# A change to a kernel

A Trainium2 kernel in Tile for eight cores. Each change is traced through the code before it is run; then its result is given, and at the end why.

## The inputs

From the reference program:

~~~python
D_MODEL = 1024
BATCH = 1
SEQ = 256
DEPTH = 1
ATTN_GROUPS = ((128, 1), (512, 4), (2048, 16))
N_ATTN_GROUPS = len(ATTN_GROUPS)
ATTN_HEADS = 8
ATTN_HEAD_DIM = D_MODEL // 16
ATTN_GROUP_WIDTH = ATTN_HEADS * ATTN_HEAD_DIM
ATTN_QKV_WIDTH = N_ATTN_GROUPS * ATTN_GROUP_WIDTH
RET_HEADS = 4
RET_KEY_DIM = D_MODEL // 8
RET_VALUE_DIM = 2 * RET_KEY_DIM
RET_QK_WIDTH = RET_HEADS * RET_KEY_DIM
RET_V_WIDTH = RET_HEADS * RET_VALUE_DIM
RET_CHUNK = 128
N_BRANCHES = 2
IN_SPLITS = (ATTN_QKV_WIDTH, ATTN_QKV_WIDTH, ATTN_QKV_WIDTH,
             RET_QK_WIDTH, RET_QK_WIDTH, RET_V_WIDTH, RET_V_WIDTH,
             D_MODEL, D_MODEL)
IN_WIDTH = sum(IN_SPLITS)
N_EXPERT_GROUPS = 4
EXPERTS_PER_GROUP = 8
N_EXPERTS = N_EXPERT_GROUPS * EXPERTS_PER_GROUP
TOP_K_IN_GROUP = 2
EXPERT_FF = D_MODEL // 2
EPS = 1e-6
kernel_name = "hybrid_dilated_attn_retention_hmoe_block"
_drawn_inputs = setup_float32
def setup_float32(seed: int = 0) -> dict:
    key = jax.random.key(0)
    ks = jax.random.split(key, 16)
    f32 = jnp.float32
    nrm = lambda k, shape, fan_in: jax.random.normal(k, shape, f32) * (fan_in ** -0.5)
    gain = lambda k, shape: 1.0 + 0.01 * jax.random.normal(k, shape, f32)
    return {
        "x": jax.random.normal(ks[0], (BATCH, SEQ, D_MODEL), f32),
        "g_mix": gain(ks[1], (DEPTH, D_MODEL)),
        "w_in": nrm(ks[2], (DEPTH, D_MODEL, IN_WIDTH), D_MODEL),
        "w_attn_branch": nrm(ks[3], (DEPTH, ATTN_GROUP_WIDTH, D_MODEL), ATTN_GROUP_WIDTH),
        "w_ret_branch": nrm(ks[4], (DEPTH, RET_V_WIDTH, D_MODEL), RET_V_WIDTH),
        "w_out": nrm(ks[5], (DEPTH, D_MODEL, D_MODEL), D_MODEL),
        "g_ffn": gain(ks[6], (DEPTH, D_MODEL)),
        "w_group_router": nrm(ks[7], (DEPTH, D_MODEL, N_EXPERT_GROUPS), D_MODEL),
        "b_group_router": 0.01 * jax.random.normal(ks[8], (DEPTH, N_EXPERT_GROUPS), f32),
        "w_expert_router": nrm(ks[9], (DEPTH, D_MODEL, N_EXPERTS), D_MODEL),
        "b_expert_router": 0.01 * jax.random.normal(ks[10], (DEPTH, N_EXPERTS), f32),
        "w_gate": nrm(ks[11], (DEPTH, N_EXPERTS, D_MODEL, EXPERT_FF), D_MODEL),
        "w_up": nrm(ks[12], (DEPTH, N_EXPERTS, D_MODEL, EXPERT_FF), D_MODEL),
        "w_down": nrm(ks[13], (DEPTH, N_EXPERTS, EXPERT_FF, D_MODEL), EXPERT_FF),
        "g_final": gain(ks[14], (D_MODEL,)),
    }
def setup_float32(seed=0):
    import zlib
    import numpy as np
    out = dict(_drawn_inputs(seed))
    spreads = {}
    factors = {'b_group_router': 3.907, 'b_expert_router': 8.0, 'g_final': 33.124, 'g_ffn': 3.133}
    for name, (base, spread) in spreads.items():
        noise = np.random.default_rng([zlib.crc32(name.encode()), seed]).standard_normal(out[name].shape)
        drawn = base * np.exp(spread * noise) if base else spread * noise
        out[name] = __import__('jax').numpy.asarray(drawn.astype(out[name].dtype))
    for name, factor in factors.items():
        out[name] = (out[name] * factor).astype(out[name].dtype)
    return out
def setup_inputs():
    return {k: jnp.asarray(v).astype(jnp.bfloat16) for k, v in setup_float32(0).items()}
~~~

## The kernel

This version passes the check below.

~~~python
from contextlib import ExitStack
import numpy as np
import ml_dtypes
from concourse import mybir
import concourse.bass as bass
BF = mybir.dt.bfloat16
F32 = mybir.dt.float32
RG = [list(range(8))]
ALU = mybir.AluOpType
ACT = mybir.ActivationFunctionType
AX = mybir.AxisListType.X
SH = ("core_a", "core_b", "hbm")
EPS = 1e-6
LOAD_AHEAD_US = 2.3
def input_shard_spec():
    return {
        "w_attn_branch": (None, None, SH),
        "w_ret_branch": (None, None, SH),
        "w_out": (None, SH, None),
        "w_gate": (None, SH, None, None),
        "w_up": (None, SH, None, None),
        "w_down": (None, SH, None, None),
    }
def _consts():
    bf = ml_dtypes.bfloat16
    q = np.arange(128)[:, None]
    k = np.arange(128)[None, :]
    mb = np.zeros((8, 128, 3, 2, 128), np.float32)
    for h in range(8):
        slope = 2.0 ** (-(h + 1))
        for g, dil in enumerate((1, 16, 4)):
            for blk in range(2):
                d = q - k + (128 if blk == 0 else 0)
                ok = (d >= 0) & (d % dil == 0) & (d <= 128 * dil)
                mb[h, :, g, blk] = np.where(ok, -slope * d, -1e30)
    mb = mb.reshape(8, 128, 768).astype(bf)
    dt = np.zeros((4, 128, 2, 128), np.float32)
    j = np.arange(128)[:, None]
    i = np.arange(128)[None, :]
    for h in range(4):
        lg = np.log1p(-(2.0 ** (-5.0 - h)))
        dt[h, :, 0] = np.where(i >= j, np.exp(lg * np.maximum(i - j, 0)), 0.0)
        dt[h, :, 1] = np.exp(lg * (i + 128 - j))
    dt = (dt * 128.0 ** -0.5).reshape(4, 128, 256).astype(np.float32)
    ident = np.eye(128, dtype=np.float32)
    tri = (j <= i).astype(np.float32)
    sel = np.zeros((128, 2, 32), np.float32)
    for p in range(128):
        for b in range(2):
            sel[p, b, b * 16 + p % 16] = 1.0
    iota = np.broadcast_to(np.arange(1, 33, dtype=np.float32), (128, 32))
    quad = (np.arange(128)[:, None] % 32 == np.arange(128)[None, :] % 32).astype(np.float32)
    perm = np.zeros((128, 32), np.float32)
    for m in range(32):
        perm[2 * (m % 16) + m // 16, m] = 1.0
    cb = np.concatenate([ident, tri, sel.reshape(128, 64), iota, quad, perm], 1).astype(bf)
    return mb, dt, cb
def kernel(tc, ins, outs):
    nc = tc.nc
    out = outs[0]
    mb_np, dt_np, cb_np = _consts()
    mb_d = nc.inline_tensor(mb_np, name="mbias")
    dt_d = nc.inline_tensor(dt_np, name="decay")
    sc_np = np.where(np.arange(8)[:, None] < 3, 0.125, 1.0) * np.ones((8, 128))
    sc_d = nc.inline_tensor(sc_np.astype(np.float32), name="qscale")
    cb_d = nc.inline_tensor(cb_np, name="cbf")
    ps_mm = nc.tensor.matmul
    V, A, PE, GP = nc.vector, nc.scalar, nc.tensor, nc.gpsimd
    with tc.sbuf_pool(name="sb", bufs=1) as sb, tc.psum_pool(name="ps", bufs=1) as psp, ExitStack() as es:
        def b1(shape, dt=F32):
            return psp.tile(shape, dt, name="b1", tag="b1", bufs=4)
        def b2(shape, dt=F32):
            return psp.tile(shape, dt, name="b2", tag="b2", bufs=2)
        def T(shape, dt, name, tag=None):
            return sb.tile(shape, dt, name=name, tag=tag or name)
        def dep(i, on):
            tc.add_manual_dep(i.ins, on.ins.name, mybir.DependencyInfo(mybir.DependencyClass.Sync, mybir.DependencyReason.DATA), reason="dma order")
        x = T([128, 2, 1024], BF, "x")
        nc.sync.dma_start(out=x[:, 0], in_=ins["x"][0, 0:128, :])
        A.dma_start(out=x[:, 1], in_=ins["x"][0, 128:256, :])
        cb = T([128, 512], BF, "cb")
        A.dma_start(out=cb[:], in_=cb_d[:, :])
        ident = cb[:, 0:128]
        tri = cb[:, 128:256]
        selm = cb[:, 256:320].rearrange("p (b m) -> p b m", b=2)
        iota = cb[:, 320:352]
        quad = cb[:, 352:480]
        perm = cb[0:32, 480:512]
        gv = T([8, 128], BF, "gv")
        nc.sync.dma_start(out=gv[:], in_=ins["g_mix"][0].rearrange("(k p) -> k p", p=128))
        pid = nc.sync.partition_id()
        win = ins["w_in"][0].rearrange("(k p) c -> p k c", p=128)
        wt = T([128, 8, 512], BF, "wt")
        wv = T([128, 8, 320], BF, "wv")
        wrq = T([128, 8, 128], BF, "wrq")
        wrk = T([128, 8, 128], BF, "wrk")
        wgr = T([128, 8, 128], BF, "wgr")
        wga = T([128, 8, 128], BF, "wga")
        wgb = T([128, 8, 128], BF, "wgb")
        chain = []
        def big(dst, src, us):
            i = nc.sync.dma_start(out=dst, in_=src)
            ahead = 0.0
            for j, d in reversed(chain):
                if ahead >= LOAD_AHEAD_US:
                    dep(i, j)
                    break
                ahead += d
            chain.append((i, us))
        def ld(dst, off, n=64):
            big(dst, win[:, :, bass.ds(off, n)], n / 88 if n < 256 else n / 163)
        hd = pid * 64
        rh = (pid // 2) * 128
        for h in range(2):
            big(wt[:, 4 * h:4 * h + 4], win[:, 4 * h:4 * h + 4, bass.ds(pid * 512, 512)], 1.57)
        scl = T([128, 1], F32, "scl")
        nc.sync.dma_start(out=scl[:], in_=sc_d[bass.ds(pid, 1), :].rearrange("o p -> p o"))
        ld(wrq[:], rh + 4608, 128)
        ld(wrk[:], rh + 5120, 128)
        mbs = T([128, 768], BF, "mbs")
        big(mbs[:], mb_d[bass.ds(pid, 1), :, :].rearrange("o p c -> p (o c)"), 0.57)
        dts = T([128, 256], F32, "dts")
        big(dts[:], dt_d[bass.ds(pid // 2, 1), :, :].rearrange("o p c -> p (o c)"), 0.4)
        ld(wv[:, :, 64:320], rh * 2 + 5632, 256)
        ld(wv[:, :, 0:64], hd + 4096)
        ld(wgr[:], pid * 128 + 6656, 128)
        ld(wga[:], pid * 128 + 7680, 128)
        ld(wgb[:], pid * 128 + 8704, 128)
        wa = T([128, 4, 128], BF, "wa")
        big(wa[:], ins["w_attn_branch"][0].rearrange("(p t) n -> p t n", t=4), 0.36)
        wrb = T([128, 8, 128], BF, "wrb")
        big(wrb[:], ins["w_ret_branch"][0].rearrange("(p t) n -> p t n", t=8), 0.79)
        wrow = T([128, 1024], BF, "wrow")
        big(wrow[:], ins["w_out"][0], 0.79)
        xo = T([32, 1024], BF, "xo")
        gfin = T([128, 256], BF, "gfin")
        wr1 = T([128, 4, 8], BF, "wr1")
        wr2 = T([128, 4, 64], BF, "wr2")
        brow = T([32, 36], BF, "brow")
        gff = T([128, 256], BF, "gff")
        small = [(xo[:], ins["x"][0, bass.ds(pid * 32, 32), :])]
        for q in range(4):
            qs = slice(q * 32, (q + 1) * 32)
            cs = slice(q * 256, (q + 1) * 256)
            small.append((gff[qs], ins["g_ffn"][0:1, cs].broadcast_to([32, 256])))
        small += [(wr1[:], ins["w_group_router"][0].rearrange("(q p j) c -> p q (j c)", p=128, j=2)),
                  (wr2[:], ins["w_expert_router"][0].rearrange("(q p j) c -> p q (j c)", p=128, j=2)),
                  (brow[:, 0:4], ins["b_group_router"][0:1, :].broadcast_to([32, 4])),
                  (brow[:, 4:36], ins["b_expert_router"][0:1, :].broadcast_to([32, 32]))]
        for q in range(4):
            small.append((gfin[q * 32:(q + 1) * 32], ins["g_final"][q * 256:(q + 1) * 256].unsqueeze(0).broadcast_to([32, 256])))
        WG = T([128, 4, 8, 512], BF, "WG")
        WU = T([128, 4, 8, 512], BF, "WU")
        WD = T([128, 4, 4, 1024], BF, "WD")
        def bulk(dst, src):
            big(dst, src, 0.79)
            if small:
                o, n = small.pop(0)
                nc.sync.dma_start(out=o, in_=n)
        for W, nm in ((WG, "w_gate"), (WU, "w_up")):
            for h in range(4):
                for e in range(4):
                    src = ins[nm][0, e].rearrange("(k p) c -> p k c", p=128)
                    bulk(W[:, e, h * 2:(h + 1) * 2], src[:, h * 2:(h + 1) * 2])
        for q in range(4):
            for e in range(4):
                bulk(WD[:, e, :, q * 256:(q + 1) * 256], ins["w_down"][0, e, :, q * 256:(q + 1) * 256].rearrange("(k p) c -> p k c", p=128))
        es.enter_context(tc.manual_schedule(engines={mybir.EngineType.PE, mybir.EngineType.Activation, mybir.EngineType.DVE}))
        wz = T([128, 512], BF, "wz")
        V.memset(wz[:], 0.0)
        ones_b = T([128, 128], BF, "ones_b")
        V.memset(ones_b[:], 1.0)
        mhalf = T([128, 2], F32, "mhalf")
        GP.memset(mhalf[:], -0.5)
        def warm(n):
            w = b1([128, 512])
            for _ in range(n):
                ps_mm(w[:], lhsT=wz[:, 0:128], rhs=wz[:], start=True, stop=True)
        hT = T([128, 8, 256], BF, "hT")
        junk = T([128, 1024], BF, "junk")
        junk2 = T([128, 1024], BF, "junk2", "xn")
        ss = T([128, 2], F32, "ss")
        rstd = T([128, 2], F32, "rstd")
        def rms(ssum, r):
            n, w = r.shape
            GP.tensor_scalar(out=r, in0=ssum, scalar1=EPS, scalar2=None, op0=ALU.add)
            GP.tensor_tensor(out=r, in0=r, in1=mhalf[0:n, 0:w], op=ALU.pow)
        warm(14)
        A.activation(junk[:], x[:, 0], ACT.Square, scale=1.0 / 32, accum_out=ss[:, 0:1])
        V.scalar_tensor_tensor(out=junk2[:], in0=x[:, 1], scalar=1.0 / 1024, in1=x[:, 1], op0=ALU.mult, op1=ALU.mult, accum_out=ss[:, 1:2])
        gp = b1([128, 8], BF)
        PE.transpose(gp[:], gv[:], ident[0:8, 0:8])
        gT = T([128, 8], F32, "gT")
        V.tensor_copy(out=gT[:], in_=gp[:])
        rms(ss[:], rstd[:])
        dh = T([128, 2, 128], BF, "dh")
        dlo = T([128, 2, 128], BF, "dlo")
        for b in range(2):
            V.tensor_scalar(out=dh[:, b], in0=ident, scalar1=rstd[:, b:b + 1], scalar2=None, op0=ALU.mult)
            V.scalar_tensor_tensor(out=dlo[:, b], in0=ident, scalar=rstd[:, b:b + 1], in1=dh[:, b], op0=ALU.mult, op1=ALU.subtract)
        warm(4)
        for b in range(2):
            xp = b2([128, 8, 128])
            for k in range(8):
                ps_mm(xp[:, k], lhsT=x[:, b, k * 128:(k + 1) * 128], rhs=dh[:, b], start=True, stop=False)
                ps_mm(xp[:, k], lhsT=x[:, b, k * 128:(k + 1) * 128], rhs=dlo[:, b], start=False, stop=True)
            sl = slice(b * 128, (b + 1) * 128)
            V.tensor_tensor(out=hT[:, 0:4, sl], in0=xp[:, 0:4], in1=gT[:, 0:4].unsqueeze(2).broadcast_to([128, 4, 128]), op=ALU.mult)
            for k in range(4, 8):
                A.activation(hT[:, k, sl], xp[:, k], ACT.Copy, scale=gT[:, k:k + 1])
        identf = T([128, 128], F32, "identf")
        quadf = T([128, 128], F32, "quadf")
        V.tensor_copy(out=identf[:], in_=ident)
        V.tensor_copy(out=quadf[:], in_=quad)
        warm(4)
        def projT(wt):
            p = b1([128, 256])
            for k in range(8):
                ps_mm(p[:], lhsT=wt[:, k], rhs=hT[:, k], start=k == 0, stop=k == 7)
            return p
        rq = T([128, 256], BF, "rq")
        rk = T([128, 256], BF, "rk")
        vpid = nc.vector.partition_id()
        ath = T([64, 8, 256], BF, "ath")
        eva = T([128, 4, 256], BF, "eva")
        evr = T([128, 8, 256], BF, "evr")
        dsb = T([128, 2, 1024], BF, "dsb")
        h2 = T([128, 4, 2, 256], BF, "h2")
        gwa = T([128, 2, 32], BF, "gwa")
        rsb = [T([128, 2, 256], BF, f"rsb{q}") for q in range(4)]
        fin = T([128, 4, 2, 256], BF, "fin")
        dsts = [ath, eva, evr, dsb, h2, gwa] + rsb + [fin]
        cc = es.enter_context(tc.collective(replica_groups=RG, shared_outs=[t[:] for t in dsts], sems=len(dsts)))
        free = list(cc.sems)
        def gather(dst, src, pat):
            r = free.pop(0)
            inc = cc.remote_dma_broadcast_einops(dst, src, remote_sem=r, **pat)
            cc.wait_inc(r, inc, acquire=[dst])
        ats = T([64, 8, 256], BF, "ats")
        for m in range(4):
            p = b1([128, 256])
            for k in range(8):
                ps_mm(p[:], lhsT=wt[:, k, m * 128:(m + 1) * 128], rhs=hT[:, k], start=k == 0, stop=k == 7)
            if m % 2 == 0:
                for h in range(2):
                    A.activation(ats[:, 2 * m + h], p[h * 64:(h + 1) * 64], ACT.Copy, scale=scl[0:64])
            else:
                for h in range(2):
                    V.tensor_scalar(out=ats[:, 2 * m + h], in0=p[h * 64:(h + 1) * 64], scalar1=scl[0:64], scalar2=None, op0=ALU.mult)
        gather(ath[:], ats[:], dict(rearrange="R p S f -> S p R f"))
        va = T([128, 2, 320], BF, "va")
        vb = T([128, 2, 2, 64], BF, "vb")
        def vproj(b):
            p = b1([128, 320])
            for k in range(8):
                ps_mm(p[:], lhsT=hT[:, k, b * 128:(b + 1) * 128], rhs=wv[:, k], start=k == 0, stop=k == 7)
            A.copy(out=va[:, b], in_=p[:])
        A.copy(out=rq[:], in_=projT(wrq)[:])
        V.tensor_copy(out=rk[:], in_=projT(wrk)[:])
        vproj(0)
        AT0 = T([128, 256], BF, "AT0")
        AT1 = T([128, 128], BF, "AT1")
        at0 = b1([128, 256])
        at1 = b1([128, 128])
        ps_mm(at0[:], lhsT=rk[:, 0:128], rhs=rq[:], start=True, stop=True)
        ps_mm(at1[:], lhsT=rk[:, 128:256], rhs=rq[:, 128:256], start=True, stop=True)
        V.tensor_tensor(out=AT0[:], in0=at0[:], in1=dts[:], op=ALU.mult)
        V.tensor_tensor(out=AT1[:], in0=at1[:], in1=dts[:, 0:128], op=ALU.mult)
        oat = T([64, 256], BF, "oat")
        ort = T([128, 256], BF, "ort")
        mneg = T([128, 2], F32, "mneg")
        den = T([128, 2], F32, "den")
        rd = T([128, 2], F32, "rd")
        S = []
        for i in range(2):
            nk = 128 * (i + 1)
            S.append(b2([128, 3, 256]))
            for g in range(3):
                qq = ath[:, (0, 2, 1)[g]]
                kk = ath[:, (3, 5, 4)[g]]
                ps_mm(S[i][:, g, 0:nk], lhsT=qq[:, i * 128:(i + 1) * 128], rhs=kk[:, 0:nk], start=True, stop=False)
                ps_mm(S[i][:, g, 0:nk], lhsT=ident, rhs=mbs[:, g * 256 + 256 - nk:(g + 1) * 256], start=False, stop=True)
        P = [T([128, 3, 128 * (i + 1)], BF, f"P{i}") for i in range(2)]
        PT = [T([128, 3 * (i + 1), 128], BF, f"PT{i}") for i in range(2)]
        def soft(i):
            nk = 128 * (i + 1)
            V.tensor_reduce(out=mneg[:, i:i + 1], in_=S[i][:, :, 0:nk], axis=mybir.AxisListType.XY, op=ALU.max, negate=True)
            A.activation(P[i][:], S[i][:, :, 0:nk], ACT.Exp, bias=mneg[:, i:i + 1], accum_out=den[:, i:i + 1])
        def scale(i):
            V.reciprocal(out=rd[:, i:i + 1], in_=den[:, i:i + 1])
            V.tensor_scalar(out=P[i][:], in0=P[i][:], scalar1=rd[:, i:i + 1], scalar2=None, op0=ALU.mult)
        def ptr(i):
            pt = b1([128, 3 * (i + 1), 128], BF)
            for j in range(3 * (i + 1)):
                PE.transpose(pt[:, j], P[i][:].rearrange("p g (n c) -> p (g n) c", c=128)[:, j], ident)
            V.tensor_copy(out=PT[i][:], in_=pt[:])
        def oval(i):
            o = b1([64, 128])
            nb = 3 * (i + 1)
            for j in range(nb):
                g, kb = (0, 2, 1)[j // (i + 1)], j % (i + 1)
                ps_mm(o[:], lhsT=va[:, kb, 0:64] if g == 2 else vb[:, kb, g], rhs=PT[i][:, j], start=j == 0, stop=j == nb - 1)
            A.copy(out=oat[:, i * 128:(i + 1) * 128], in_=o[:])
        vt = b1([128, 2, 2, 64], BF)
        for g in range(2):
            for b in range(2):
                PE.transpose(vt[:, b, g], ath[:, 6 + g, b * 128:(b + 1) * 128], ident[0:64, 0:64])
        soft(0)
        soft(1)
        V.tensor_copy(out=vb[:], in_=vt[:])
        vproj(1)
        scale(0)
        scale(1)
        grp, sw, th = [], [], []
        for i in range(2):
            g_ = b1([128, 128])
            for k in range(8):
                ps_mm(g_[:], lhsT=hT[:, k, i * 128:(i + 1) * 128], rhs=wgr[:, k], start=k == 0, stop=k == 7)
            grp.append(g_)
            th.append(T([128, 128], F32, f"th{i}"))
            A.activation(th[i][:], g_[:], ACT.Tanh, scale=0.5)
        ptr(0)
        y = b2([128, 2, 512])
        ps_mm(y[:, 0, 0:256], lhsT=AT0[:, 0:128], rhs=va[:, 0, 64:320], start=True, stop=True)
        ps_mm(y[:, 1, 0:256], lhsT=AT0[:, 128:256], rhs=va[:, 0, 64:320], start=True, stop=False)
        ps_mm(y[:, 1, 0:256], lhsT=AT1[:], rhs=va[:, 1, 64:320], start=False, stop=True)
        st = T([128, 2, 6], F32, "st")
        mv = T([128, 2, 2], F32, "mv")
        rs_ = T([128, 2], F32, "rs_")
        ptr(1)
        for i in range(2):
            V.bn_stats(out=st[:, i], in_=y[:, i, 0:256])
            V.bn_aggr(out=mv[:, i], in_=st[:, i])
        rms(mv[:, :, 1], rs_[:])
        oval(0)
        oval(1)
        gather(eva[:], oat[:], dict(repeat="R (q t) f -> S (R q) t f", sizes=dict(t=4)))
        yn = T([128, 2, 128], F32, "yn")
        og = T([128, 2, 128], BF, "og")
        for i in range(2):
            sw.append(T([128, 128], F32, f"sw{i}"))
            V.scalar_tensor_tensor(out=sw[i][:], in0=th[i][:], scalar=1.0, in1=grp[i][:], op0=ALU.add, op1=ALU.mult)
        for i in range(2):
            V.tensor_scalar(out=yn[:, i], in0=y[:, i, bass.ds((vpid % 2) * 128, 128)], scalar1=mv[:, i, 0:1], scalar2=rs_[:, i:i + 1], op0=ALU.subtract, op1=ALU.mult)
            V.scalar_tensor_tensor(out=og[:, i], in0=yn[:, i], scalar=0.5, in1=sw[i][:], op0=ALU.mult, op1=ALU.mult)
        tha = T([128, 256], F32, "tha")
        thb = T([128, 256], F32, "thb")
        A.activation(tha[:], projT(wga)[:], ACT.Tanh, scale=0.5)
        otp = b1([128, 256], BF)
        for i in range(2):
            PE.transpose(otp[:, i * 128:(i + 1) * 128], og[:, i], ident)
        V.tensor_copy(out=ort[:], in_=otp[:])
        gather(evr[:], ort[:], dict(repeat="R (q t) f -> S (R q) t f", sizes=dict(t=8)))
        A.activation(thb[:], projT(wgb)[:], ACT.Tanh, scale=0.5)
        wrg = T([128, 4, 2, 36], F32, "wrg")
        warm(6)
        pa = b1([128, 256])
        pb = b1([128, 256])
        for r in range(4):
            ps_mm(pa[:], lhsT=wa[:, r], rhs=eva[:, r], start=r == 0, stop=r == 3)
        for r in range(8):
            ps_mm(pb[:], lhsT=wrb[:, r], rhs=evr[:, r], start=r == 0, stop=r == 7)
        m1 = T([128, 256], F32, "m1")
        m2 = T([128, 256], F32, "m2")
        mg = T([128, 256], BF, "mg")
        V.scalar_tensor_tensor(out=m1[:], in0=tha[:], scalar=1.0, in1=pa[:], op0=ALU.add, op1=ALU.mult)
        V.scalar_tensor_tensor(out=m2[:], in0=thb[:], scalar=1.0, in1=pb[:], op0=ALU.add, op1=ALU.mult)
        V.tensor_tensor(out=mg[:], in0=m1[:], in1=m2[:], op=ALU.add)
        dl = T([128, 2, 1024], BF, "dl", "xn")
        for b in range(2):
            for hf in range(2):
                p = b1([128, 512])
                ps_mm(p[:], lhsT=mg[:].rearrange("p (t b) -> p t b", b=2)[:, :, b], rhs=wrow[:, hf * 512:(hf + 1) * 512], start=True, stop=True)
                if hf == 0:
                    A.activation(dl[:, b, 0:512], p[:], ACT.Copy, scale=0.5)
                else:
                    V.tensor_scalar(out=dl[:, b, 512:1024], in0=p[:], scalar1=0.5, scalar2=None, op0=ALU.mult)
        gather(dsb[:], dl[:], dict(rearrange="R (S a) b c -> S (R a) b c"))
        V.tensor_copy(out=wrg[:, :, :, 0:4], in_=wr1[:].rearrange("p q (j c) -> p q j c", j=2))
        V.tensor_copy(out=wrg[:, :, :, 4:36], in_=wr2[:].rearrange("p q (j c) -> p q j c", j=2))
        warm(6)
        zd = b1([128, 256])
        for b in (2, 0, 1):
            for q in range(4):
                ps_mm(zd[q * 32:(q + 1) * 32, :], lhsT=perm if b == 2 else selm[:, b], rhs=(xo if b == 2 else dsb[:, b])[:, q * 256:(q + 1) * 256],
                      start=b == 2, stop=b == 1, tile_position=(0, q * 32), skip_group_check=True)
        x2 = T([128, 256], F32, "x2")
        ss2 = T([128, 1], F32, "ss2")
        rstd2 = T([128, 1], F32, "rstd2")
        h2o = T([128, 256], BF, "h2o")
        x2g = T([128, 256], F32, "x2g")
        A.activation(junk[:, 0:256], zd[:], ACT.Square, scale=1.0 / 32, accum_out=ss2[:])
        V.tensor_tensor(out=x2g[:], in0=zd[:], in1=gff[:], op=ALU.mult)
        sq = b1([128, 1])
        ps_mm(sq[:], lhsT=quadf[:], rhs=ss2[:], start=True, stop=True)
        V.tensor_scalar(out=rstd2[:], in0=sq[:], scalar1=EPS, scalar2=None, op0=ALU.add)
        xtp = b1([128, 2, 128])
        for j in range(2):
            PE.transpose(xtp[:, j], x2g[:].rearrange("p (c j) -> p c j", j=2)[:, :, j], identf[:])
        x2T = T([128, 2, 128], F32, "x2T", "wrq")
        V.tensor_copy(out=x2T[:], in_=xtp[:])
        A.copy(out=x2[:], in_=zd[:])
        GP.tensor_tensor(out=rstd2[:], in0=rstd2[:], in1=mhalf[:, 0:1], op=ALU.pow)
        V.tensor_scalar(out=h2o[:], in0=x2g[:], scalar1=rstd2[:], scalar2=None, op0=ALU.mult)
        gather(h2[:], h2o[:], dict(repeat="R (q b a) f -> S (R a) q b f", sizes=dict(q=4, b=2)))
        lgp = b1([32, 36])
        for j in range(2):
            for q in range(4):
                ps_mm(lgp[:], lhsT=x2T[:, j, q * 32:(q + 1) * 32], rhs=wrg[:, q, j], start=j + q == 0, stop=j + q == 4)
        z = b1([128, 256])
        for q in range(4):
            ps_mm(z[q * 32:(q + 1) * 32, :], lhsT=identf[:, q * 32:(q + 1) * 32], rhs=x2[:], start=True, stop=False,
                  tile_position=(0, q * 32), skip_group_check=True)
        warm(14)
        logit = T([32, 36], F32, "logit")
        V.scalar_tensor_tensor(out=logit[:], in0=lgp[:], scalar=rstd2[0:32], in1=brow[:], op0=ALU.mult, op1=ALU.add)
        gmx = T([32, 1], F32, "gmx")
        V.tensor_reduce(out=gmx[:], in_=logit[:, 0:4], axis=AX, op=ALU.max, negate=True)
        gex = T([32, 4], F32, "gex")
        gsum = T([32, 1], F32, "gsum")
        A.activation(gex[:], logit[:, 0:4], ACT.Exp, bias=gmx[:], accum_out=gsum[:])
        goff = T([32, 4], F32, "goff")
        V.tensor_scalar(out=goff[:], in0=logit[:, 0:4], scalar1=gmx[:], scalar2=0.0, op0=ALU.add, op1=ALU.is_lt)
        em = T([32, 32], F32, "em")
        V.scalar_tensor_tensor(out=em[:].rearrange("p (g e) -> p g e", g=4), in0=goff[:].unsqueeze(2).broadcast_to([32, 4, 8]), scalar=-1e30,
                               in1=logit[:, 4:36].rearrange("p (g e) -> p g e", g=4), op0=ALU.mult, op1=ALU.add)
        top = T([32, 8], F32, "top")
        V.max(out=top[:], in_=em[:])
        ntop = T([32, 1], F32, "ntop")
        V.tensor_scalar(out=ntop[:], in0=top[:, 0:1], scalar1=-1.0, scalar2=None, op0=ALU.mult)
        ex = T([32, 32], F32, "ex")
        A.activation(ex[:], em[:], ACT.Exp, bias=ntop[:])
        exs = T([32, 32], F32, "exs")
        esum = T([32, 1], F32, "esum")
        V.scalar_tensor_tensor(out=exs[:], in0=em[:], scalar=top[:, 1:2], in1=ex[:], op0=ALU.is_ge, op1=ALU.mult, accum_out=esum[:])
        gden = T([32, 1], F32, "gden")
        V.tensor_tensor(out=gden[:], in0=esum[:], in1=gsum[:], op=ALU.mult)
        V.reciprocal(out=gden[:], in_=gden[:])
        gw = T([32, 32], BF, "gw")
        V.tensor_scalar(out=gw[:], in0=exs[:], scalar1=gden[:], scalar2=None, op0=ALU.mult)
        gather(gwa[:], gw[:], dict(repeat="R (b a) c -> S (R a) b c", sizes=dict(b=2)))
        gwo = T([128, 2, 4], F32, "gwo")
        V.tensor_copy(out=gwo[:], in_=gwa[:, :, bass.ds(vpid * 4, 4)])
        selo = T([128, 2, 4], BF, "selo")
        V.tensor_scalar(out=selo[:], in0=gwo[:], scalar1=0.0, scalar2=None, op0=ALU.is_gt)
        pos = b1([128, 2, 4])
        ps_mm(pos[:, 0], lhsT=tri, rhs=selo[:, 0], start=True, stop=True)
        ps_mm(pos[:, 1], lhsT=ones_b[:], rhs=selo[:, 0], start=True, stop=False)
        ps_mm(pos[:, 1], lhsT=tri, rhs=selo[:, 1], start=False, stop=True)
        warm(2)
        posm = T([128, 2, 4], F32, "posm")
        V.tensor_tensor(out=posm[:], in0=pos[:], in1=selo[:], op=ALU.mult)
        disp = T([128, 2, 4, 32], BF, "disp")
        V.tensor_tensor(out=disp[:].rearrange("p b e s -> p (b e) s"), in0=iota.unsqueeze(1).broadcast_to([128, 8, 32]),
                        in1=posm[:].rearrange("p b e -> p (b e)").unsqueeze(2).broadcast_to([128, 8, 32]), op=ALU.is_equal)
        hs = T([128, 8, 128], BF, "hs", "wt")
        for hf in range(2):
            hp = b1([128, 4, 128])
            for k in range(4):
                kk = hf * 4 + k
                for b in range(2):
                    ps_mm(hp[:, k], lhsT=h2[:, kk // 2, b, (kk % 2) * 128:(kk % 2 + 1) * 128], rhs=disp[:, b].rearrange("p e s -> p (e s)"),
                          start=b == 0, stop=b == 1)
            (V.tensor_copy if hf == 0 else A.copy)(out=hs[:, hf * 4:(hf + 1) * 4], in_=hp[:])
        dG = T([128, 2, 4, 32], BF, "dG")
        for b in range(2):
            V.scalar_tensor_tensor(out=dG[:, b], in0=disp[:, b], scalar=0.5, in1=gwo[:, b].unsqueeze(2).broadcast_to([128, 4, 32]),
                                   op0=ALU.mult, op1=ALU.mult)
        dgp = b1([128, 2, 128], BF)
        for b in range(2):
            PE.transpose(dgp[:, b], dG[:, b].rearrange("p e s -> p (e s)"), ident)
        dGT = T([128, 2, 128], BF, "dGT")
        A.copy(out=dGT[:], in_=dgp[:])
        G = b1([128, 512])
        U = b1([128, 512])
        def up(o, W, sl):
            for k in range(8):
                for e in range(4):
                    ps_mm(o[e * 32:(e + 1) * 32], lhsT=hs[:, k, e * 32:(e + 1) * 32], rhs=W[:, e, k, sl], start=k == 0, stop=k == 7,
                          tile_position=(0, e * 32), skip_group_check=True)
        thg = T([128, 512], F32, "thg", "ats")
        hid = T([128, 512], BF, "hid", "x")
        up(G, WG, slice(0, 512))
        A.activation(thg[:], G[:], ACT.Tanh, scale=0.5)
        V.scalar_tensor_tensor(out=thg[:], in0=thg[:], scalar=1.0, in1=G[:], op0=ALU.add, op1=ALU.mult)
        up(U, WU, slice(0, 512))
        for h in range(2):
            sl = slice(h * 256, (h + 1) * 256)
            V.tensor_tensor(out=hid[:, sl], in0=thg[:, sl], in1=U[:, sl], op=ALU.mult)
        hdp = b1([128, 4, 128], BF)
        for k in range(4):
            PE.transpose(hdp[:, k], hid[:, k * 128:(k + 1) * 128], ident)
        hdT = T([128, 4, 128], BF, "hdT")
        V.tensor_copy(out=hdT[:], in_=hdp[:])
        ysb = [T([128, 2, 256], BF, f"ysb{q}", ("wga", "wgb", "wgr", "wrk")[q]) for q in range(4)]
        x3 = T([128, 256], F32, "x3")
        ssz = T([128, 1], F32, "ssz")
        def reduce(q):
            sl = slice(q * 32, (q + 1) * 32)
            for b in range(2):
                ps_mm(z[sl, :], lhsT=selm[:, b], rhs=rsb[q][:, b], start=False, stop=b == 1, tile_position=(0, q * 32), skip_group_check=True)
            A.activation(junk[sl, 0:256], z[sl], ACT.Square, scale=1.0 / 32, accum_out=ssz[sl])
            V.tensor_tensor(out=x3[sl], in0=z[sl], in1=gfin[sl], op=ALU.mult)
        for q in range(4):
            Y = b1([128, 256])
            for e in range(4):
                for k in range(4):
                    ps_mm(Y[e * 32:(e + 1) * 32, :], lhsT=hdT[:, k, e * 32:(e + 1) * 32], rhs=WD[:, e, k, q * 256:(q + 1) * 256],
                          start=k == 0, stop=k == 3, tile_position=(0, e * 32), skip_group_check=True)
            Ys = T([128, 256], BF, f"Ys{q}")
            A.copy(out=Ys[:], in_=Y[:])
            p = [b1([128, 256]), b2([128, 256])]
            for b in range(2):
                ps_mm(p[b][:], lhsT=dGT[:, b], rhs=Ys[:], start=True, stop=True)
            V.tensor_copy(out=ysb[q][:, 0], in_=p[0][:])
            A.copy(out=ysb[q][:, 1], in_=p[1][:])
            gather(rsb[q][:], ysb[q][:], dict(rearrange="R (S a) b c -> S (R a) b c"))
            if q > 0:
                reduce(q - 1)
        reduce(3)
        sz = b1([128, 1])
        rz = T([128, 1], F32, "rz")
        ps_mm(sz[:], lhsT=quadf[:], rhs=ssz[:], start=True, stop=True)
        V.tensor_scalar(out=rz[:], in0=sz[:], scalar1=EPS, scalar2=None, op0=ALU.add)
        GP.tensor_tensor(out=rz[:], in0=rz[:], in1=mhalf[:, 0:1], op=ALU.pow)
        fo = T([128, 256], BF, "fo")
        V.tensor_scalar(out=fo[:], in0=x3[:], scalar1=rz[:], scalar2=None, op0=ALU.mult)
        gather(fin[:], fo[:], dict(repeat="R (q b a) f -> S (R a) q b f", sizes=dict(q=4, b=2)))
        for b in range(2):
            (nc.sync, A)[b].dma_start(out=out[0].rearrange("(p b) (q f) -> b p q f", b=2, q=4)[b], in_=fin[:, :, b])
~~~

## The check

Each version is built for the chip and then run in the instruction-level simulator with its race detector on. The run must end, and the outputs must be finite and agree with the reference within bounds. A version can fail by a data race, a semaphore race, a deadlock, NaN or inf, wrong values, a read of memory that it has not written, or a refusal by the build. The simulator fills memory that was never written with NaN and refuses most reads of bytes that still belong to an earlier tile. Tile gives a tile its slot at its first write; tiles of one tag take their slots in the order in which the code first writes them, while other ready work may be reordered; a deadlock over slots is found when the kernel is built.

## Change 1, to the kernel above

~~~diff
--- before.py
+++ after.py
@@ -1,6 +1,5 @@
 from contextlib import ExitStack
 import numpy as np
-import ml_dtypes
 from concourse import mybir
 import concourse.bass as bass
 BF = mybir.dt.bfloat16
@@ -21,49 +20,16 @@
         "w_up": (None, SH, None, None),
         "w_down": (None, SH, None, None),
     }
-def _consts():
-    bf = ml_dtypes.bfloat16
-    q = np.arange(128)[:, None]
-    k = np.arange(128)[None, :]
-    mb = np.zeros((8, 128, 3, 2, 128), np.float32)
-    for h in range(8):
-        slope = 2.0 ** (-(h + 1))
-        for g, dil in enumerate((1, 16, 4)):
-            for blk in range(2):
-                d = q - k + (128 if blk == 0 else 0)
-                ok = (d >= 0) & (d % dil == 0) & (d <= 128 * dil)
-                mb[h, :, g, blk] = np.where(ok, -slope * d, -1e30)
-    mb = mb.reshape(8, 128, 768).astype(bf)
-    dt = np.zeros((4, 128, 2, 128), np.float32)
-    j = np.arange(128)[:, None]
-    i = np.arange(128)[None, :]
-    for h in range(4):
-        lg = np.log1p(-(2.0 ** (-5.0 - h)))
-        dt[h, :, 0] = np.where(i >= j, np.exp(lg * np.maximum(i - j, 0)), 0.0)
-        dt[h, :, 1] = np.exp(lg * (i + 128 - j))
-    dt = (dt * 128.0 ** -0.5).reshape(4, 128, 256).astype(np.float32)
-    ident = np.eye(128, dtype=np.float32)
-    tri = (j <= i).astype(np.float32)
-    sel = np.zeros((128, 2, 32), np.float32)
-    for p in range(128):
-        for b in range(2):
-            sel[p, b, b * 16 + p % 16] = 1.0
-    iota = np.broadcast_to(np.arange(1, 33, dtype=np.float32), (128, 32))
-    quad = (np.arange(128)[:, None] % 32 == np.arange(128)[None, :] % 32).astype(np.float32)
-    perm = np.zeros((128, 32), np.float32)
-    for m in range(32):
-        perm[2 * (m % 16) + m // 16, m] = 1.0
-    cb = np.concatenate([ident, tri, sel.reshape(128, 64), iota, quad, perm], 1).astype(bf)
-    return mb, dt, cb
+def _per_core():
+    t = np.zeros((8, 128, 4), np.float32)
+    for c in range(8):
+        t[c] = (0.125 if c < 3 else 1.0, -(2.0 ** -(c + 1)), np.log1p(-(2.0 ** (-5.0 - c // 2))), -0.5 * np.log(128.0))
+    return t
 def kernel(tc, ins, outs):
     nc = tc.nc
     out = outs[0]
-    mb_np, dt_np, cb_np = _consts()
-    mb_d = nc.inline_tensor(mb_np, name="mbias")
-    dt_d = nc.inline_tensor(dt_np, name="decay")
-    sc_np = np.where(np.arange(8)[:, None] < 3, 0.125, 1.0) * np.ones((8, 128))
-    sc_d = nc.inline_tensor(sc_np.astype(np.float32), name="qscale")
-    cb_d = nc.inline_tensor(cb_np, name="cbf")
+    pc_d = nc.inline_tensor(_per_core(), name="per_core")
+    I32 = mybir.dt.int32
     ps_mm = nc.tensor.matmul
     V, A, PE, GP = nc.vector, nc.scalar, nc.tensor, nc.gpsimd
     with tc.sbuf_pool(name="sb", bufs=1) as sb, tc.psum_pool(name="ps", bufs=1) as psp, ExitStack() as es:
@@ -78,14 +44,6 @@
         x = T([128, 2, 1024], BF, "x")
         nc.sync.dma_start(out=x[:, 0], in_=ins["x"][0, 0:128, :])
         A.dma_start(out=x[:, 1], in_=ins["x"][0, 128:256, :])
-        cb = T([128, 512], BF, "cb")
-        A.dma_start(out=cb[:], in_=cb_d[:, :])
-        ident = cb[:, 0:128]
-        tri = cb[:, 128:256]
-        selm = cb[:, 256:320].rearrange("p (b m) -> p b m", b=2)
-        iota = cb[:, 320:352]
-        quad = cb[:, 352:480]
-        perm = cb[0:32, 480:512]
         gv = T([8, 128], BF, "gv")
         nc.sync.dma_start(out=gv[:], in_=ins["g_mix"][0].rearrange("(k p) -> k p", p=128))
         pid = nc.sync.partition_id()
@@ -113,14 +71,13 @@
         rh = (pid // 2) * 128
         for h in range(2):
             big(wt[:, 4 * h:4 * h + 4], win[:, 4 * h:4 * h + 4, bass.ds(pid * 512, 512)], 1.57)
-        scl = T([128, 1], F32, "scl")
-        nc.sync.dma_start(out=scl[:], in_=sc_d[bass.ds(pid, 1), :].rearrange("o p -> p o"))
+        pc = T([128, 4], F32, "pc")
+        nc.sync.dma_start(out=pc[:], in_=pc_d[bass.ds(pid, 1), :, :].rearrange("o p c -> p (o c)"))
+        gr4 = T([4, 2, 256], BF, "gr4")
+        nc.sync.dma_start(out=gr4[:, 0], in_=ins["g_ffn"][0].rearrange("(q f) -> q f", q=4))
+        nc.sync.dma_start(out=gr4[:, 1], in_=ins["g_final"][:].rearrange("(q f) -> q f", q=4))
         ld(wrq[:], rh + 4608, 128)
         ld(wrk[:], rh + 5120, 128)
-        mbs = T([128, 768], BF, "mbs")
-        big(mbs[:], mb_d[bass.ds(pid, 1), :, :].rearrange("o p c -> p (o c)"), 0.57)
-        dts = T([128, 256], F32, "dts")
-        big(dts[:], dt_d[bass.ds(pid // 2, 1), :, :].rearrange("o p c -> p (o c)"), 0.4)
         ld(wv[:, :, 64:320], rh * 2 + 5632, 256)
         ld(wv[:, :, 0:64], hd + 4096)
         ld(wgr[:], pid * 128 + 6656, 128)
@@ -139,16 +96,10 @@
         brow = T([32, 36], BF, "brow")
         gff = T([128, 256], BF, "gff")
         small = [(xo[:], ins["x"][0, bass.ds(pid * 32, 32), :])]
-        for q in range(4):
-            qs = slice(q * 32, (q + 1) * 32)
-            cs = slice(q * 256, (q + 1) * 256)
-            small.append((gff[qs], ins["g_ffn"][0:1, cs].broadcast_to([32, 256])))
         small += [(wr1[:], ins["w_group_router"][0].rearrange("(q p j) c -> p q (j c)", p=128, j=2)),
                   (wr2[:], ins["w_expert_router"][0].rearrange("(q p j) c -> p q (j c)", p=128, j=2)),
                   (brow[:, 0:4], ins["b_group_router"][0:1, :].broadcast_to([32, 4])),
                   (brow[:, 4:36], ins["b_expert_router"][0:1, :].broadcast_to([32, 32]))]
-        for q in range(4):
-            small.append((gfin[q * 32:(q + 1) * 32], ins["g_final"][q * 256:(q + 1) * 256].unsqueeze(0).broadcast_to([32, 256])))
         WG = T([128, 4, 8, 512], BF, "WG")
         WU = T([128, 4, 8, 512], BF, "WU")
         WD = T([128, 4, 4, 1024], BF, "WD")
@@ -166,12 +117,42 @@
             for e in range(4):
                 bulk(WD[:, e, :, q * 256:(q + 1) * 256], ins["w_down"][0, e, :, q * 256:(q + 1) * 256].rearrange("(k p) c -> p k c", p=128))
         es.enter_context(tc.manual_schedule(engines={mybir.EngineType.PE, mybir.EngineType.Activation, mybir.EngineType.DVE}))
+        Di = T([128, 256], I32, "Di")
+        GP.iota(Di[:], pattern=[[-1, 256]], base=128, channel_multiplier=1)
+        pm_i = T([32, 32], I32, "pm_i")
+        bk_i = T([4, 128], I32, "bk_i")
+        iota = T([128, 32], BF, "iota")
         wz = T([128, 512], BF, "wz")
         V.memset(wz[:], 0.0)
         ones_b = T([128, 128], BF, "ones_b")
         V.memset(ones_b[:], 1.0)
         mhalf = T([128, 2], F32, "mhalf")
         GP.memset(mhalf[:], -0.5)
+        GP.iota(bk_i[:], pattern=[[-1, 4], [0, 32]], base=0, channel_multiplier=1)
+        GP.iota(pm_i[:], pattern=[[-1, 2], [-2, 16]], base=0, channel_multiplier=1)
+        GP.iota(iota[:], pattern=[[1, 32]], base=1, channel_multiplier=0, allow_small_or_imprecise_dtypes=True)
+        ident = T([128, 128], BF, "ident")[:]
+        tri = T([128, 128], BF, "tri")[:]
+        selm = T([128, 2, 32], BF, "selm")
+        perm = T([32, 32], BF, "perm")[:]
+        blk = T([4, 128], BF, "blk")
+        X16 = T([128, 256], I32, "X16")
+        X4 = T([128, 256], I32, "X4")
+        X32 = T([128, 128], I32, "X32")
+        mbs = T([128, 768], BF, "mbs")
+        dts = T([128, 256], F32, "dts")
+        bia = T([128, 256], F32, "bia")
+        dd = T([128, 256], F32, "dd")
+        identf = T([128, 128], F32, "identf")
+        quadf = T([128, 128], F32, "quadf")
+        def cmp(out, in_, v, op):
+            V.tensor_scalar(out=out, in0=in_, scalar1=v, scalar2=None, op0=op)
+        V.memset(selm[:], 0.0)
+        cmp(ident, Di[:, 0:128], 128, ALU.is_equal)
+        cmp(X16[:], Di[:], 15, ALU.bitwise_and)
+        cmp(X4[:], Di[:], 3, ALU.bitwise_and)
+        V.tensor_scalar(out=dd[:], in0=Di[:], scalar1=-1.0, scalar2=128.0, op0=ALU.mult, op1=ALU.add)
+        cmp(blk[:], bk_i[:], 0, ALU.is_equal)
         def warm(n):
             w = b1([128, 512])
             for _ in range(n):
@@ -208,10 +189,24 @@
             V.tensor_tensor(out=hT[:, 0:4, sl], in0=xp[:, 0:4], in1=gT[:, 0:4].unsqueeze(2).broadcast_to([128, 4, 128]), op=ALU.mult)
             for k in range(4, 8):
                 A.activation(hT[:, k, sl], xp[:, k], ACT.Copy, scale=gT[:, k:k + 1])
-        identf = T([128, 128], F32, "identf")
-        quadf = T([128, 128], F32, "quadf")
-        V.tensor_copy(out=identf[:], in_=ident)
-        V.tensor_copy(out=quadf[:], in_=quad)
+        cmp(X32[:], Di[:, 0:128], 31, ALU.bitwise_and)
+        cmp(identf[:], Di[:, 0:128], 128, ALU.is_equal)
+        cmp(quadf[:], X32[:], 0, ALU.is_equal)
+        cmp(tri, Di[:, 0:128], 128, ALU.is_le)
+        cmp(perm, pm_i[:], 0, ALU.is_equal)
+        for b in range(2):
+            cmp(selm[:, b, 16 * b:16 * b + 16], X16[:, 0:16], 0, ALU.is_equal)
+        GP.affine_select(out=dd[:], in_=dd[:], pattern=[[1, 256]], compare_op=ALU.is_ge, fill=1e6, base=0, channel_multiplier=-1)
+        A.activation(dts[:], dd[:], ACT.Exp, scale=pc[:, 2:3], bias=pc[:, 3:4])
+        GP.tensor_scalar(out=bia[:], in0=Di[:], scalar1=pc[:, 1:2], scalar2=None, op0=ALU.mult)
+        GP.affine_select(out=bia[:], in_=bia[:], pattern=[[-1, 256]], compare_op=ALU.is_ge, fill=-1e30, base=128, channel_multiplier=1)
+        GP.affine_select(out=mbs[:, 0:256], in_=bia[:], pattern=[[1, 256]], compare_op=ALU.is_ge, fill=-1e30, base=0, channel_multiplier=-1)
+        for g, X in ((1, X16), (2, X4)):
+            V.scalar_tensor_tensor(out=mbs[:, g * 256:(g + 1) * 256], in0=X[:], scalar=-1e30, in1=bia[:], op0=ALU.mult, op1=ALU.add)
+        gb = b1([128, 2, 256])
+        ps_mm(gb[:].rearrange("p i f -> p (i f)"), lhsT=blk[:], rhs=gr4[:].rearrange("p i f -> p (i f)"), start=True, stop=True)
+        A.copy(out=gff[:], in_=gb[:, 0])
+        A.copy(out=gfin[:], in_=gb[:, 1])
         warm(4)
         def projT(wt):
             p = b1([128, 256])
@@ -230,7 +225,7 @@
         rsb = [T([128, 2, 256], BF, f"rsb{q}") for q in range(4)]
         fin = T([128, 4, 2, 256], BF, "fin")
         dsts = [ath, eva, evr, dsb, h2, gwa] + rsb + [fin]
-        cc = es.enter_context(tc.collective(replica_groups=RG, shared_outs=[t[:] for t in dsts], sems=len(dsts)))
+        cc = es.enter_context(tc.collective(replica_groups=RG, shared_outs=[t[:] for t in dsts], sems=len(dsts) + 1))
         free = list(cc.sems)
         def gather(dst, src, pat):
             r = free.pop(0)
@@ -243,10 +238,10 @@
                 ps_mm(p[:], lhsT=wt[:, k, m * 128:(m + 1) * 128], rhs=hT[:, k], start=k == 0, stop=k == 7)
             if m % 2 == 0:
                 for h in range(2):
-                    A.activation(ats[:, 2 * m + h], p[h * 64:(h + 1) * 64], ACT.Copy, scale=scl[0:64])
+                    A.activation(ats[:, 2 * m + h], p[h * 64:(h + 1) * 64], ACT.Copy, scale=pc[0:64, 0:1])
             else:
                 for h in range(2):
-                    V.tensor_scalar(out=ats[:, 2 * m + h], in0=p[h * 64:(h + 1) * 64], scalar1=scl[0:64], scalar2=None, op0=ALU.mult)
+                    V.tensor_scalar(out=ats[:, 2 * m + h], in0=p[h * 64:(h + 1) * 64], scalar1=pc[0:64, 0:1], scalar2=None, op0=ALU.mult)
         gather(ath[:], ats[:], dict(rearrange="R p S f -> S p R f"))
         va = T([128, 2, 320], BF, "va")
         vb = T([128, 2, 2, 64], BF, "vb")
@@ -500,10 +495,14 @@
             for b in range(2):
                 ps_mm(z[sl, :], lhsT=selm[:, b], rhs=rsb[q][:, b], start=False, stop=b == 1, tile_position=(0, q * 32), skip_group_check=True)
             A.activation(junk[sl, 0:256], z[sl], ACT.Square, scale=1.0 / 32, accum_out=ssz[sl])
+            if q == 0:
+                V.tensor_scalar(out=ssz[sl], in0=ssz[sl], scalar1=EPS, scalar2=None, op0=ALU.add)
             V.tensor_tensor(out=x3[sl], in0=z[sl], in1=gfin[sl], op=ALU.mult)
         for q in range(4):
             Y = b1([128, 256])
             for e in range(4):
+                if e == 3:
+                    warm(2)
                 for k in range(4):
                     ps_mm(Y[e * 32:(e + 1) * 32, :], lhsT=hdT[:, k, e * 32:(e + 1) * 32], rhs=WD[:, e, k, q * 256:(q + 1) * 256],
                           start=k == 0, stop=k == 3, tile_position=(0, e * 32), skip_group_check=True)
@@ -521,10 +520,11 @@
         sz = b1([128, 1])
         rz = T([128, 1], F32, "rz")
         ps_mm(sz[:], lhsT=quadf[:], rhs=ssz[:], start=True, stop=True)
-        V.tensor_scalar(out=rz[:], in0=sz[:], scalar1=EPS, scalar2=None, op0=ALU.add)
-        GP.tensor_tensor(out=rz[:], in0=rz[:], in1=mhalf[:, 0:1], op=ALU.pow)
+        GP.tensor_tensor(out=rz[:], in0=sz[:], in1=mhalf[:, 0:1], op=ALU.pow)
         fo = T([128, 256], BF, "fo")
         V.tensor_scalar(out=fo[:], in0=x3[:], scalar1=rz[:], scalar2=None, op0=ALU.mult)
-        gather(fin[:], fo[:], dict(repeat="R (q b a) f -> S (R a) q b f", sizes=dict(q=4, b=2)))
-        for b in range(2):
-            (nc.sync, A)[b].dma_start(out=out[0].rearrange("(p b) (q f) -> b p q f", b=2, q=4)[b], in_=fin[:, :, b])
+        for h in range(2):
+            gather(fin[:, 2 * h:2 * h + 2], fo[64 * h:64 * h + 64], dict(repeat="R (q b a) f -> S (R a) q b f", sizes=dict(q=2, b=2)))
+        for h in range(2):
+            for b in range(2):
+                (nc.sync, A)[b].dma_start(out=out[0].rearrange("(p b) (q f) -> b p q f", b=2, q=4)[b, :, 2 * h:2 * h + 2], in_=fin[:, 2 * h:2 * h + 2, b])
~~~

### Trace

1. The diff in order.
   - `_consts` and its four inline tensors go; `_per_core` gives `pc_d` [8,128,4], and `I32` is defined.
   - The `cb` load and its slices go; `scl` becomes `pc` [128,4] F32; `gr4` [4,2,256] is loaded on `nc.sync`; the loads of `mbs` and `dts` go.
   - Eight entries leave `small` (the four `gff` and four `gfin` pieces).
   - GpSimd iotas write `Di`, `bk_i`, `pm_i`, `iota`; `ident`, `tri`, `selm`, `perm`, `blk`, `X16`, `X4`, `X32`, `dd`, `bia` are new SBUF tiles.
   - After the `hT` loop, masks and decay are built, and a `gb` tile of tag `b1` feeds `gff` and `gfin`.
   - `sems` becomes `len(dsts) + 1`; the `ats` scaling reads `pc[0:64, 0:1]`.
   - `reduce(0)` adds EPS to `ssz`; `warm(2)` enters the Y loop; the GpSimd `pow` reads `sz`; the last gather and the output stores split in two.

2. `pc`. Columns are 0.125 or 1.0, minus slope, log decay by `c // 2`, and -0.5 ln 128. The load picks row `pid`, so core 3 gets scale 1.0, slope -1/16 and head 1. That equals the old `sc_np`, slope and `pid // 2` selection. The DMA writes all 128 partitions before `pc[0:64, 0:1]`, `pc[:, 1:2]`, `pc[:, 2:3]` and `pc[:, 3:4]` are read, and Tile tracks it.

3. Does `Di` carry the right distances? `pattern=[[-1, 256]], base=128, channel_multiplier=1` gives 128 + p - k. For k = 0..127 that is d of block 0; for k = 128..255 it is p - (k - 128), block 1. `ident` is `Di[:, 0:128] == 128`, hence p = k. `tri` is `Di <= 128`, hence p <= k, as `j <= i` was. `X32 == 0` is p = k mod 32, the old `quad`. `X16[:, 0:16] == 0` is p % 16 = k, which goes into columns 16b of `selm` after the memset to 0. All agree.

4. `perm` and `blk`. `pm_i` at m = 16a + b is p - a - 2b; zero where p = 2(m % 16) + m // 16. For m = 17, p = 3, as before. `bk_i` is p - q over [4,32], so `blk` row q is one on columns 32q..32q+31. The matmul against `gr4` puts g[q*256 + f] on partitions of quarter q, for `g_ffn` in `gb[:, 0]` and `g_final` in `gb[:, 1]`. One factor is 1.0 and the others 0, so bf16 values pass exactly. The output is 512 fp32, one bank.

5. Decay. `dd = 128 - Di` is k - p. The `affine_select` keeps k - p >= 0 and fills 1e6 elsewhere. Block 0 gives i - j where i >= j; columns 128 and up give i + 128 - j, always positive. `Exp(lg * dd + bias)` with bias ln(128^-0.5) matches; at 1e6 with lg near -0.004 the exponent is about -3900, which gives 0. No infinity arises.

6. Mask. `bia = -slope * Di`, replaced by -1e30 where 128 + p - k < 0. For g = 0 another select demands k - p >= 0, hence d <= 128. For g = 1 and 2, `X * -1e30 + bia` is at most 16e30 in size, finite in bf16, and zero remainder leaves `bia`. Dilation 16 and 4 sit in slots 1 and 2, as (1, 16, 4) did. The limits 2048 and 512 exceed the largest d of 255. `mbs`, `dts`, `gff` and `gfin` are all written before their readers later in the code.

7. Does `iota` still fit its use? It is now a tile object without `[:]`, and the unchanged line calls `iota.unsqueeze(1).broadcast_to([128, 8, 32])`. Elsewhere `unsqueeze` is called on sliced views. Whether a tile has that method cannot be read from the printed lines. It remains a possible build error, not a certain one. `selm` is also unsliced, but only indexed.

8. Semaphores. `dsts` holds 6 + 4 + 1 = 11 tiles. Gathers are ath, eva, evr, dsb, h2, gwa, four rsb, and two for fin: 12. `sems` is 12, and each `free.pop(0)` gets its own. For h = 0 and 1, `fo[0:64]` and `fo[64:128]` go to `fin[:, 0:2]` and `fin[:, 2:4]` with q = 2: disjoint halves. The stores read the same q pairs, so all four output pieces are covered.

9. Slots of `b1`. `z` is held from the router to `reduce(3)`, leaving three slots. A trip q writes Y, then w of `warm(2)` before e = 3, then `p[0]`. Y is freed by `A.copy(out=Ys...)`, w by its own last matmul, `p[0]` by the `ysb` copy. On q = 0 the other slots come from G, U and hdp, whose last readers precede. On q = 1 Y needs a slot w or Y0 has left. On q = 3 the same holds, and `sz` follows. w occupies its own bank, so `start=True` there does not clear Y's bits. No cycle forms.

10. EPS. `quadf` sums four partitions p mod 32. `reduce(0)` adds EPS to partitions 0..31 only, so each sum of `ssz` holds EPS once: `sz` = mean square + EPS, equal to the old value. That removes the need for the DVE add.

11. With that add went the PSUM evacuation. The remaining lines are `sz = b1([128, 1])`, `ps_mm(sz[:], lhsT=quadf[:], rhs=ssz[:], ...)`, and `GP.tensor_tensor(out=rz[:], in0=sz[:], in1=mhalf[:, 0:1], op=ALU.pow)`. `b1` allocates from `psp`, made by `tc.psum_pool`. So `in0` of a GpSimd instruction lies in PSUM. Formerly `V.tensor_scalar(out=rz[:], in0=sz[:], ...)` copied it into SBUF and GpSimd read `rz`.

12. Is that legal? The Trainium skill's page on PSUM states that GpSimd has no PSUM port and that any GpSimd operation with a PSUM operand fails the back end's verifier. `GP` is fixed to `nc.gpsimd`, so no engine choice can move the instruction to VectorE. The other new GpSimd instructions use `Di`, `dd`, `bia`, `mbs` and `pc`, all SBUF; this one stands alone.

13. Weighing. The arithmetic of the generated constants, the gather counts and the slots hold up. The PSUM operand of the GpSimd `pow` is certain on every schedule and is met when the instruction is built or verified, before any run. The bare `iota` tile is a lesser doubt that would also end at the build. The forecast is a refusal by the build over `in0=sz[:]`.

Verdict before the run: the build refuses it (chance of passing: 3 in 100).

### Result

The version was refused by the build.

~~~text
ValueError: I-1007 (InstTensorTensor): ins[0], tensor 'b1_1004', is in PSUM, which the Pool engine (nc.gpsimd) cannot read or write, and the compiler refuses it. Issue this instruction on nc.vector or nc.scalar, or give it a tensor in SBUF
~~~

## Trying a fix

Steps 11 and 12 of the trace found it. The instruction I-1007 is the GpSimd `pow` with `in0=sz[:]`, and `ins[0]`, tensor `b1_1004`, is that `sz` of tag `b1`. VectorE can evacuate `sz` into `rz` first; no other printed GpSimd line reads PSUM.

~~~diff
--- before.py
+++ after.py
@@ -521,5 +521,6 @@
         rz = T([128, 1], F32, "rz")
         ps_mm(sz[:], lhsT=quadf[:], rhs=ssz[:], start=True, stop=True)
-        GP.tensor_tensor(out=rz[:], in0=sz[:], in1=mhalf[:, 0:1], op=ALU.pow)
+        V.tensor_copy(out=rz[:], in_=sz[:])
+        GP.tensor_tensor(out=rz[:], in0=rz[:], in1=mhalf[:, 0:1], op=ALU.pow)
         fo = T([128, 256], BF, "fo")
         V.tensor_scalar(out=fo[:], in0=x3[:], scalar1=rz[:], scalar2=None, op0=ALU.mult)
~~~

GpSimd now reads only `rz` and `mhalf`, both in SBUF, and EPS stays counted once through `reduce(0)`. The copy adds no tile and no semaphore. The likeliest fault hidden so far is space: the tags of the pool `sb` sum to about 218,000 bytes per partition, above the roughly 208 KiB usable, if that limit binds. The rest of the trace's arithmetic holds, so a pass is somewhat likelier. Chance of passing: 64 in 100.

The patched version was refused by the build.

~~~text
ValueError: Not enough space for pool "sb" with 213.96875 kb per partition, max_allocated=0 in MemoryType.SB. There was 207.8740234375 kb per partition left
Pool allocated at kernel.py:35
~~~

### A second try, on top of the first

The first fault is gone, and the space fault it hid now shows. The pool `sb` wants 213.96875 KiB per partition and 207.8740234375 is left, so 6.0947265625 KiB, or 6241 bytes, are too many. Change 1 drops `cb` and `scl` but adds `Di`, `X16`, `X4`, `bia`, `dd` and `gr4` of 1024 bytes, `X32` and `bk_i` of 512 and smaller tiles, each under its own tag with `bufs=1`, so each keeps its bytes to the end. These eight are dead once the masks and gains are built. A repair can reuse their slots: `x3`, `m1`, `m2`, `x2`, `x2g`, `yn`, `h2o` and `fo` have exactly the same sizes and are first written later. The pairs save 6 * 1024 + 2 * 512 = 7168 bytes.

~~~diff
--- before.py
+++ after.py
@@ -331,5 +331,5 @@
         oval(1)
         gather(eva[:], oat[:], dict(repeat="R (q t) f -> S (R q) t f", sizes=dict(t=4)))
-        yn = T([128, 2, 128], F32, "yn")
+        yn = T([128, 2, 128], F32, "yn", "gr4")
         og = T([128, 2, 128], BF, "og")
         for i in range(2):
@@ -356,6 +356,6 @@
         for r in range(8):
             ps_mm(pb[:], lhsT=wrb[:, r], rhs=evr[:, r], start=r == 0, stop=r == 7)
-        m1 = T([128, 256], F32, "m1")
-        m2 = T([128, 256], F32, "m2")
+        m1 = T([128, 256], F32, "m1", "X16")
+        m2 = T([128, 256], F32, "m2", "X4")
         mg = T([128, 256], BF, "mg")
         V.scalar_tensor_tensor(out=m1[:], in0=tha[:], scalar=1.0, in1=pa[:], op0=ALU.add, op1=ALU.mult)
@@ -380,9 +380,9 @@
                 ps_mm(zd[q * 32:(q + 1) * 32, :], lhsT=perm if b == 2 else selm[:, b], rhs=(xo if b == 2 else dsb[:, b])[:, q * 256:(q + 1) * 256],
                       start=b == 2, stop=b == 1, tile_position=(0, q * 32), skip_group_check=True)
-        x2 = T([128, 256], F32, "x2")
+        x2 = T([128, 256], F32, "x2", "bia")
         ss2 = T([128, 1], F32, "ss2")
         rstd2 = T([128, 1], F32, "rstd2")
-        h2o = T([128, 256], BF, "h2o")
-        x2g = T([128, 256], F32, "x2g")
+        h2o = T([128, 256], BF, "h2o", "X32")
+        x2g = T([128, 256], F32, "x2g", "dd")
         A.activation(junk[:, 0:256], zd[:], ACT.Square, scale=1.0 / 32, accum_out=ss2[:])
         V.tensor_tensor(out=x2g[:], in0=zd[:], in1=gff[:], op=ALU.mult)
@@ -489,5 +489,5 @@
         V.tensor_copy(out=hdT[:], in_=hdp[:])
         ysb = [T([128, 2, 256], BF, f"ysb{q}", ("wga", "wgb", "wgr", "wrk")[q]) for q in range(4)]
-        x3 = T([128, 256], F32, "x3")
+        x3 = T([128, 256], F32, "x3", "Di")
         ssz = T([128, 1], F32, "ssz")
         def reduce(q):
@@ -523,5 +523,5 @@
         V.tensor_copy(out=rz[:], in_=sz[:])
         GP.tensor_tensor(out=rz[:], in0=rz[:], in1=mhalf[:, 0:1], op=ALU.pow)
-        fo = T([128, 256], BF, "fo")
+        fo = T([128, 256], BF, "fo", "bk_i")
         V.tensor_scalar(out=fo[:], in0=x3[:], scalar1=rz[:], scalar2=None, op0=ALU.mult)
         for h in range(2):
~~~

The pool falls from 213.96875 to 206.96875 KiB, under the 207.8740234375 left. Each late tile's first write waits only for early readers of its partner, all earlier in the code and none dependent on the late tile, so no slot cycle forms. No shared pair is live together. What remains is a fault that only a run can show, in the generated masks or the split last gather. Chance of passing: 82 in 100.

The patched version passed the check.

The run confirms both refusals gone and the values within bounds; the patched version was not run on a chip. The eight retags were tested together. The patch cures both faults. It gives up the bare `sz` read and separate slots, so a late tile waits for its partner's release. "waits only for early readers of its partner" is false: `m1` also waits for `tha` and `pa`. Elsewhere, EPS could return to the VectorE instruction that evacuates `sz`, replacing the `ssz` addition.

## Why change 1 failed

The rule that decides the first refusal is that GpSimd cannot touch PSUM. The Trainium skill's page on PSUM states it, and the build's message agrees.

Before the change, `V.tensor_scalar(out=rz[:], in0=sz[:], scalar1=EPS, ...)` did two jobs: it added EPS and carried the sum to SBUF. The change moved only the addition, into `reduce(0)`.

The second refusal follows from how a pool counts space. A tag with `bufs=1` holds one slot, as large as its largest tile, for the whole pool, even after the tile's last reader. Within a pool, tiles that are not placed by hand (`offset=`) share bytes only through a common tag. The first kernel already used this for `x2T` in `wrq` and `hid` in `x`; the change gave each new mask tile a tag of its own.

The build refuses the failing version, so no program exists and nothing reaches a chip.

The trace in hindsight. Step 11 decided the first refusal by naming the evacuation that left with the add; step 12 supplied the rule.

Step 12 is false in its list: "The other new GpSimd instructions use `Di`, `dd`, `bia`, `mbs` and `pc`". Three more are written by the new iotas, `bk_i`, `pm_i` and `iota`, making eight names; all eight are SBUF tiles, so the conclusion stands. Step 1 is false in "`_consts` and its four inline tensors": three of them held what `_consts` returned, and the fourth, `qscale`, held `sc_np`, which the kernel computed itself. All four do go.

Recounted and right: 11 entries in `dsts`, 12 gathers, 12 semaphores, EPS once per `quadf` sum, exponent about -3900 for the smallest decay.

Step 7's doubt about `iota.unsqueeze(1)` is settled: the patched version keeps that line and passes.

No step added up SBUF space, and step 13 weighed no such fault. The first try's run shows that the failing version would not have fitted either, because that patch added no tile.

To carry over. When a change removes a VectorE or ScalarE instruction that read a PSUM tile, look at which engine now reads that tile: a GpSimd instruction left as the reader is refused, even if the removed arithmetic was correctly moved elsewhere. When a change adds tiles, add up the pool's tags as well: one refusal by the build can hide another, and within a pool whose tiles are not placed by hand (`offset=`) a dead tile frees bytes only for tiles that share its tag.
